# A change to a kernel

A Trainium2 kernel in Tile for eight cores. Each change is traced through the code before it is run; then its result is given, and at the end why.

## The inputs

From the reference program:

~~~python
D_MODEL = 2048
BATCH = 1
SEQ = 256
DEPTH = 1
CHUNK = 64
EPS = 1e-6
PLE_DIM = 256
POOL_WINDOWS = (2, 4, 8, 16)
POOL_WIDTH = D_MODEL // 2
POOL_GROUP_DIM = POOL_WIDTH // len(POOL_WINDOWS)
SGU_BLOCK = 128
SGU_GROUPS = 8
SGU_WIDTH = D_MODEL // 2
SGU_GROUP_DIM = SGU_WIDTH // SGU_GROUPS
N_IN = POOL_WIDTH + 2 * SGU_WIDTH
N_EXPERT_GROUPS = 4
EXPERTS_PER_GROUP = 8
N_EXPERTS = N_EXPERT_GROUPS * EXPERTS_PER_GROUP
TOP_K_EXPERT = 2
D_EXPERT = D_MODEL // 4
MOE_BLOCK_ROWS = 256
kernel_name = "hybrid_pool_sgu_hmoe_block"
~~~

The reference program's inputs, by name, type and shape, before any split over the cores:

~~~text
x: bfloat16 [1, 256, 2048]
p: bfloat16 [1, 1, 256, 256]
g_mix: bfloat16 [1, 2048]
w_in: bfloat16 [1, 2048, 3072]
w_pool: bfloat16 [1, 4, 256, 256]
pool_scale: bfloat16 [1, 1024]
w_branch_a: bfloat16 [1, 1024, 2048]
sgu_ln_g: bfloat16 [1, 1024]
sgu_ln_b: bfloat16 [1, 1024]
w_spatial: bfloat16 [1, 8, 128, 128]
b_spatial: bfloat16 [1, 8, 128]
w_branch_b: bfloat16 [1, 1024, 2048]
w_merge_gate: bfloat16 [1, 2048, 4096]
b_merge_gate: bfloat16 [1, 4096]
w_out: bfloat16 [1, 2048, 2048]
g_ffn: bfloat16 [1, 2048]
w_router_group: bfloat16 [1, 2048, 4]
b_router_group: bfloat16 [1, 4]
w_router_expert: bfloat16 [1, 4, 2048, 8]
b_router_expert: bfloat16 [1, 4, 8]
w_exp_gate: bfloat16 [1, 32, 2048, 512]
w_exp_up: bfloat16 [1, 32, 2048, 512]
w_exp_down: bfloat16 [1, 32, 512, 2048]
g_ple: bfloat16 [1, 2048]
w_ple_gate: bfloat16 [1, 2048, 2048]
b_ple_gate: bfloat16 [1, 2048]
w_ple_up: bfloat16 [1, 256, 2048]
g_final: bfloat16 [2048]
~~~

## The kernel

This version passes the check below. Parts that the changes do not touch are left out, as marked.

~~~python
import numpy as np
import concourse.bass as bass
from concourse import mybir
from concourse.masks import make_identity
BF = mybir.dt.bfloat16
FH = mybir.dt.float16
F32 = mybir.dt.float32
U32 = mybir.dt.uint32
ACT = mybir.ActivationFunctionType
OP = mybir.AluOpType
AX = mybir.AxisListType
ALL = ("core_a", "core_b", "hbm")
GROUPS = [list(range(8))]
D = 2048
EPS = 1e-6
SQD = float(D) ** 0.5
CAP = 64
COMPUTE = (mybir.EngineType.PE, mybir.EngineType.Activation, mybir.EngineType.DVE, mybir.EngineType.Pool)
CHUNKS = ((0, 512), (512, 512), (1024, 512), (1536, 256), (1792, 256))
def input_shard_spec():
    return {
        "w_branch_a": (None, None, ALL),
# ... lines 23 to 37 left out
    }
def _pool_tables():
    t = np.zeros((4, 256, 256), np.float32)
    for g, w in enumerate((2, 4, 8, 16)):
        for i in range(256):
            lo = max(0, i - w + 1)
            t[g, lo : i + 1, i] = 1.0 / min(i + 1, w)
            t[g, i, i] -= 1.0
    return t
def kernel(tc, ins, outs):
# ... lines 48 to 61 left out
    ):
        def ps(name, dt=F32):
            return psp.tile([128, 512 if dt == F32 else 1024], dt, name=name, tag="ps")
        mhalf = sb.tile([128, 2], F32, name="mhalf")
        nc.vector.memset(mhalf[:], -0.5)
        def rsqrt(dst, src, eps):
            w = dst.shape[1]
            nc.vector.tensor_scalar(dst, src, eps, None, OP.add)
            nc.gpsimd.tensor_tensor(dst, dst, mhalf[:, 0:w], OP.pow)
        pss = ps2.tile([128, 512], F32, name="pss")[:, 0:32]
        pz = [ps2.tile([128, 512], F32, name=f"pz{i}")[:, 0:256] for i in range(2)]
        def warm(n, after):
            for _ in range(n):
                tc.keep_in_program_order(
                    nc.tensor.matmul(pz[0], lhsT=after[:, 0:128], rhs=after, start=True, stop=True)
                )
        stA = sb.tile([128, 8, 4], F32, name="stA")
        agp = sb.tile([128, 8, 256], FH, name="agp", tag="c4", bufs=2)
        ags = sb.tile([128, 8, 256], FH, name="ags", tag="c4", bufs=2)
        awr = sb.tile([128, 8, 72], BF, name="awr")
        ax1 = sb.tile([128, 2, D], FH, name="ax1", tag="c8", bufs=2)
        agx = sb.tile([128, 8, 512], BF, name="agx", tag="c8", bufs=2)
        art = sb.tile([128, 2, 6], F32, name="art")
# ... lines 85 to 89 left out
        cc = front.__enter__()
        def gather(dst, src, sem, pat="R p f -> S p R f", **kw):
            inc = cc.remote_dma_broadcast_einops(dst, src, remote_sem=cc.sems[sem], repeat=pat, **kw)
            cc.wait_inc(cc.sems[sem], inc, acquire=[dst])
        def exchange(dst, src, sem, pat, **kw):
            inc = cc.remote_dma_broadcast_einops(dst, src, remote_sem=cc.sems[sem], rearrange=pat, **kw)
            cc.wait_inc(cc.sems[sem], inc, acquire=[dst])
        from concourse.mybir import DependencyClass, DependencyInfo, DependencyReason
        paced = []
        INFLIGHT = 4
        def load(dst, src, pace=True):
            d = nc.sync.dma_start(out=dst, in_=src)
            if pace:
                if len(paced) >= INFLIGHT:
                    tc.add_manual_dep(
                        d.ins,
                        paced[-INFLIGHT].ins.name,
                        DependencyInfo(DependencyClass.Sync, DependencyReason.DATA),
                        reason="bounded number of bulk loads in flight",
                    )
                paced.append(d)
            return d
        RING = 12
        def ring(name):
            return wp.tile([128, 16, 256], BF, name=name, tag="ring", bufs=RING)
        def pieces(dst, src, axis=1):
            n = dst.shape[axis] // 4
            for z in range(4):
                load(dst[:, z * n : z * n + n], src[:, z * n : z * n + n])
        rows = lambda ap: ap.rearrange("(r p) -> r p", p=128)
        vec = sb.tile([40, 128], BF, name="vec")
        nc.vector.memset(vec[:], 0.0)
        vg = sb.tile([32, 128], BF, name="vg")
        wsp = sb.tile([128, 128], BF, name="wsp")
# ... lines 124 to 131 left out
        xt = sb.tile([128, 2, D], BF, name="xt", tag="act8", bufs=2)
# ... lines 133 to 141 left out
        bt = sb.tile([128, 2, 256], FH, name="bt")
        xr = sb.tile([128, 512], BF, name="xr", tag="t1", bufs=4)
        wr = sb.tile([128, 2, 36], BF, name="wr")
        pt = sb.tile([128, 2, 256], BF, name="pt", tag="t1", bufs=4)
        wpu = sb.tile([128, 2, 256], BF, name="wpu", tag="t1", bufs=4)
        perm4 = sb.tile([128, 4], F32, name="perm4")
# ... lines 148 to 158 left out
            (vec[35:36, 4:36], ins["b_router_expert"][:, :, :].rearrange("a g e -> a (g e)")),
            (vg[0:16, :], rows(ins["g_ffn"][0])),
            (vg[16:32, :], rows(ins["g_ple"][0])),
            (wr[:, :, 0:4], ins["w_router_group"][0].rearrange("(m p) g -> p m g", p=128)),
        ]
        for m in range(2):
            small.append(
                (
                    wr[:, m, 4:36].rearrange("p (g e) -> p g e", g=4),
                    ins["w_router_expert"][0, :, m * 128 : (m + 1) * 128, :].rearrange("g p e -> p g e"),
                )
            )
        for j in range(4):
            small.append(
                (xr[j * 32 : (j + 1) * 32, :], ins["x"][0, bass.ds(pid_s * 32, 32), j * 512 : (j + 1) * 512])
            )
        small += [
            (perm4[:], sel_tab[:, :].rearrange("(c p) n -> p c n", p=128)[:, bass.ds(pid_s, 1)].squeeze(1)),
            (pt[:], ins["p"][0, 0].rearrange("(i p) n -> p i n", p=128)),
            (wpu[:], ins["w_ple_up"][0].rearrange("(k p) n -> p k n", p=128)),
        ]
        def some(n):
            for _ in range(min(n, len(small))):
                load(*small.pop(0), pace=False)
        some(3)
        wmg_d = ins["w_merge_gate"][0].rearrange("(j p) n -> p j n", p=128)
        wmg = [ring("wmg0"), ring("wmg1")]
        for q in range(2):
            for z in range(4):
                load(
                    wmg[q][:, z * 4 : z * 4 + 4, :],
                    wmg_d[:, z * 4 : z * 4 + 4, bass.ds(pid_s * 256 + 2048 * q, 256)],
                )
                some(1)
        wpl = sb.tile([128, 8, 256], BF, name="wpl")
        wab = ring("wab")
        wba, wbb = wab[:, 0:8, :], wab[:, 8:16, :]
        for dst, src in (
            (wpl[:], ins["w_pool"][0].rearrange("g (i p) n -> p (g i) n", p=128)),
            (wba, ins["w_branch_a"][0].rearrange("(k p) n -> p k n", p=128)),
            (wbb, ins["w_branch_b"][0].rearrange("(k p) n -> p k n", p=128)),
        ):
            for z in range(2):
                load(dst[:, z * 4 : z * 4 + 4], src[:, z * 4 : z * 4 + 4])
                some(1)
        wo = ring("wo")[:].rearrange("p a b -> p (a b)").rearrange("p (k n) -> p k n", n=D)
        for k in range(2):
            for z in range(2):
                load(
                    wo[:, k, z * 1024 : (z + 1) * 1024],
                    ins["w_out"][0, k * 128 : (k + 1) * 128, z * 1024 : (z + 1) * 1024],
                )
                some(1)
        some(9)
        wgd, wud, wdd = ins["w_exp_gate"][0], ins["w_exp_up"][0], ins["w_exp_down"][0]
        gu = [[[None] * 2 for _ in range(2)] for _ in range(4)]
        order = [
            (e, w, kh) for q in range(2) for kh in range(2) for w in range(2) for e in (2 * q, 2 * q + 1)
        ]
        def load_gu(e, w, kh):
            t = ring(f"gu{e}{w}{kh}")[:].rearrange("p a b -> p (a b)").rearrange("p (k n) -> p k n", n=512)
            pieces(t, (wgd, wud)[w][e, kh * 1024 : kh * 1024 + 1024].rearrange("(j p) n -> p j n", p=128))
            gu[e][w][kh] = t
        for o in order[:RING]:
            load_gu(*o)
        junkg = sb.tile([128, 2], F32, name="junkg")
        nc.scalar.activation(junkg[:], mhalf[:], ACT.Gelu_apprx_tanh)
        identf = sb.tile([128, 128], F32, name="identf")
        make_identity(nc, identf[:])
        ident = sb.tile([128, 128], BF, name="ident")
        nc.vector.tensor_copy(ident[:], identf[:])
        ones = sb.tile([128, 128], BF, name="ones")
        nc.vector.memset(ones[:], 1.0)
        onesf = sb.tile([128, 128], F32, name="onesf")
        nc.vector.memset(onesf[:], 1.0)
        ustr = sb.tile([128, 128], BF, name="ustr")
        nc.gpsimd.affine_select(
            out=ustr[:], in_=ones[:], compare_op=OP.is_gt, fill=0.0, base=0, pattern=[[1, 128]], channel_multiplier=-1
        )
        self32 = sb.tile([128, 2, 32], F32, name="self32")
        nc.vector.memset(self32[:], 0.0)
        sel = sb.tile([128, 2, 32], BF, name="sel")
        t32 = sb.tile([128, 32], F32, name="t32")
        for a in range(2):
            nc.vector.tensor_reduce(
                self32[:, a, a * 16 : a * 16 + 16], identf[:].rearrange("q (r p) -> q p r", p=16), AX.X, OP.add
            )
        nc.vector.tensor_copy(sel[:], self32[:])
        nc.vector.tensor_reduce(t32[:], identf[:].rearrange("q (j t) -> q t j", t=32), AX.X, OP.add)
        io64i = sb.tile([128, CAP], mybir.dt.int32, name="io64i")
        nc.gpsimd.iota(io64i[:], pattern=[[1, CAP]], base=0, channel_multiplier=0)
        io64 = sb.tile([128, CAP], F32, name="io64")
        nc.vector.tensor_copy(io64[:], io64i[:])
        iogi = sb.tile([128, 4, 8], mybir.dt.int32, name="iogi")
        nc.gpsimd.iota(iogi[:], pattern=[[1, 4], [0, 8]], base=0, channel_multiplier=0)
        iog = sb.tile([128, 32], F32, name="iog")
        nc.vector.tensor_copy(iog[:], iogi[:].rearrange("p a b -> p (a b)"))
        pgm = ps("pgm", BF)
        nc.tensor.transpose(pgm[:, 0:16], vec[0:16, :], ident[0:16, 0:16])
        gmixT = sb.tile([128, 16], F32, name="gmixT")
        nc.vector.tensor_scalar(gmixT[:], pgm[:, 0:16], SQD, None, OP.mult)
        hT = sb.tile([128, 16, 256], FH, name="hT", tag="act8", bufs=2)
        for jj in range(4):
            pT = ps("pT", BF)
            for j4 in range(4):
                j = jj * 4 + j4
                for i in range(2):
                    nc.tensor.transpose(
                        pT[:, j4 * 256 + i * 128 : j4 * 256 + i * 128 + 128], xt[:, i, j * 128 : (j + 1) * 128], ident[:]
                    )
            for j4 in range(4):
                j = jj * 4 + j4
                if j4 % 2:
                    nc.scalar.activation(
                        hT[:, j, :], pT[:, j4 * 256 : j4 * 256 + 256], ACT.Copy, scale=gmixT[:, j : j + 1]
                    )
                else:
                    nc.vector.tensor_scalar(
                        hT[:, j, :], pT[:, j4 * 256 : j4 * 256 + 256], gmixT[:, j : j + 1], None, OP.mult
                    )
        ssx4 = sb.tile([128, 2, 2], F32, name="ssx4")
        for hf in range(2):
            cols = slice(hf * 1024, hf * 1024 + 1024)
            junk = [sb.tile([128, 1024], BF, name="junk", tag="x2k", bufs=2) for _ in range(2)]
            nc.scalar.activation(junk[0][:], xt[:, 0, cols], ACT.Square, accum_out=ssx4[:, 0, hf : hf + 1])
            nc.vector.scalar_tensor_tensor(
                junk[1][:], xt[:, 1, cols], 1.0, xt[:, 1, cols], OP.mult, OP.mult, accum_out=ssx4[:, 1, hf : hf + 1]
            )
        ssx = sb.tile([128, 2], F32, name="ssx")
        nc.vector.tensor_reduce(ssx[:], ssx4[:], AX.X, OP.add)
        rsx = sb.tile([128, 2], F32, name="rsx")
        rsqrt(rsx[:], ssx[:], D * EPS)
        warm(18, hT[:, 8, :])
        gv = sb.tile([128, 2, 128], F32, name="gv", tag="j1", bufs=2)
        st = sb.tile([128, 2, 2], F32, name="st")
        asb = sb.tile([128, 2, 128], FH, name="asb")
        junk3 = sb.tile([128, 128], F32, name="junk3")
# ... lines 296 to 310 left out
        dg = sb.tile([128, 2, 128], F32, name="dg", tag="j1", bufs=2)
# ... lines 312 to 314 left out
        rxb = sb.tile([128, 256], F32, name="rxb")
        nc.vector.tensor_copy(rxb[:], prx[:, 0:256])
        pvec = ps("pvec", BF)
        nc.tensor.transpose(pvec[:, 0:40], vec[:], ident[0:40, 0:40])
        vt = sb.tile([128, 40], F32, name="vt")
        nc.vector.tensor_copy(vt[:], pvec[:, 0:40])
        lngT, lnbT = vt[:, 16:17], vt[:, 17:18]
        pscT = lambda k: vt[:, 18 + k : 19 + k]
        bmgh = sb.tile([128, 4], F32, name="bmgh")
        nc.vector.tensor_scalar(bmgh[:], vt[:, 36:40], 0.5, None, OP.mult)
        def row_bcast(dst, r):
            nc.tensor.matmul(
                dst, lhsT=ident[0:40, r : r + 1].to_broadcast([40, 128]), rhs=vec[:], start=True, stop=True
            )
        nc.vector.memset(wsp[0:64, 64:128], 0.0)
        pws = ps("pws", BF)
        nc.tensor.transpose(pws[:, 0:128], wsp[:], ident[:])
        wsT = sb.tile([128, 128], BF, name="wsT")
        nc.vector.tensor_copy(wsT[:], pws[:, 0:128])
        pbb = ps("pbb")
        nc.tensor.matmul(pbb[:, 0:128], lhsT=ones[:], rhs=wsT[:], start=True, stop=True)
        row_bcast(pbb[:, 128:256], 34)
        bsb = sb.tile([128, 128], F32, name="bsb")
        nc.vector.tensor_copy(bsb[:], pbb[:, 128:256])
        BB = sb.tile([128, 128], F32, name="BB")
# ... lines 340 to 343 left out
        poolT = sb.tile([128, 256], FH, name="poolT")
# ... lines 345 to 349 left out
        uT = sb.tile([128, 256], F32, name="uT")
        nc.vector.tensor_tensor(uT[:], pu[:, 0:256], rxb[:], OP.mult)
        nc.scalar.activation(uT[:], uT[:], ACT.Gelu_apprx_tanh)
        stS = sb.tile([128, 4], F32, name="stS")
        nc.vector.tensor_reduce(stS[:], stA[:].rearrange("p r f -> p f r"), AX.X, OP.add)
        mus = sb.tile([128, 2, 2], F32, name="mus")
        nc.vector.tensor_scalar(mus[:], stS[:].rearrange("p (i s) -> p i s", s=2), 1.0 / 1024, None, OP.mult)
        var = sb.tile([128, 2], F32, name="var")
        nc.vector.tensor_tensor(var[:], mus[:, :, 0], mus[:, :, 0], OP.mult)
        nc.vector.tensor_tensor(var[:], mus[:, :, 1], var[:], OP.subtract)
        nc.vector.tensor_scalar(var[:], var[:], 0.0, None, OP.max)
        rsv = sb.tile([128, 2], F32, name="rsv")
        rsqrt(rsv[:], var[:], EPS)
        vn = sb.tile([128, 2, 128], FH, name="vn")
# ... lines 364 to 367 left out
        sg1 = sb.tile([128, 256], F32, name="sg1", tag="j1", bufs=2)
        sguT = sb.tile([128, 256], FH, name="sguT")
# ... lines 370 to 375 left out
        gt = sb.tile([128, 4, 256], FH, name="gt")
        for q in range(4):
# ... lines 378 to 386 left out
            zg = sb.tile([128, 256], F32, name="zg", tag="j1", bufs=2)
            nc.vector.tensor_tensor(zg[:], pg[:, 0:256], rxb[:], OP.mult)
            nc.scalar.activation(gt[:, q, :], zg[:], ACT.Tanh, bias=bmgh[:, q : q + 1], scale=0.5)
        ypT = sb.tile([128, 8, 256], FH, name="ypT", tag="act8", bufs=2)
# ... lines 391 to 405 left out
        mt = sb.tile([128, 2, 2, 128], FH, name="mt", tag="t1", bufs=4)
        ta = sb.tile([128, 2, 256], F32, name="ta", tag="f2", bufs=3)
        tb = sb.tile([128, 2, 256], F32, name="tb", tag="f2", bufs=3)
        for (w, src, t, q0) in ((wba, ypT, ta, 0), (wbb, ags, tb, 2)):
            py = ps("py")
# ... lines 411 to 434 left out
        part = sb.tile([128, 2, D], FH, name="part", tag="act8", bufs=2)
# ... lines 436 to 456 left out
        rb = sb.tile([128, 640], F32, name="rb")
# ... lines 458 to 465 left out
        pgv = ps("pgv", BF)
        nc.tensor.transpose(pgv[:, 0:32], vg[:], ident[0:32, 0:32])
        gT = sb.tile([128, 32], F32, name="gT")
        nc.vector.tensor_scalar(gT[:], pgv[:, 0:32], SQD, None, OP.mult)
        gffnT, gpleT = gT[:, 0:16], gT[:, 16:32]
        spread = sb.tile([16, 4, 4, 32], BF, name="spread")
        nc.vector.tensor_copy(
            spread[:],
            ident[0:16, 0:16].rearrange("r (j c) -> r c j", c=4).unsqueeze(3).to_broadcast([16, 4, 4, 32]),
        )
        pgb = ps("pgb")
# ... lines 477 to 484 left out
        gffnb = sb.tile([128, 512], F32, name="gffnb")
        nc.vector.tensor_scalar(gffnb[:], pgb[:], SQD, None, OP.mult)
        wrg = sb.tile([128, 16, 36], F32, name="wrg")
# ... lines 488 to 494 left out
        for kk in range(2):
            for i in range(2):
                nc.tensor.transpose(
                    ppT[:, kk * 256 + i * 128 : kk * 256 + i * 128 + 128], pt[:, i, kk * 128 : (kk + 1) * 128], ident[:]
                )
        pTs = sb.tile([128, 2, 256], BF, name="pTs", tag="t1", bufs=4)
# ... lines 501 to 511 left out
        pup = sb.tile([128, 512], F32, name="pup")
# ... lines 513 to 523 left out
        x1 = sb.tile([128, 512], F32, name="x1")
        nc.vector.scalar_tensor_tensor(x1[:], px1[:], 0.5, xr[:], OP.mult, OP.add)
        xg = sb.tile([128, 512], BF, name="xg", tag="t1", bufs=4)
        nc.vector.tensor_tensor(xg[:], x1[:], gffnb[:], OP.mult)
        gather(agx[:], xg[:], 5, "R (q p) f -> S (R p) q f", sizes={"q": 8})
        ssp = sb.tile([128, 1], F32, name="ssp")
        junk4 = sb.tile([128, 512], F32, name="junk4", tag="f2", bufs=3)
# ... lines 531 to 533 left out
        x1T = sb.tile([128, 16, 32], F32, name="x1T")
# ... lines 535 to 542 left out
        rt = sb.tile([32, 6], F32, name="rt")
        nc.vector.memset(rt[:], 0.0)
        rs1 = rt[:, 0:1]
        nc.vector.tensor_scalar(rs1, plg[0:32, 64:65], D * EPS, None, OP.add)
        nc.gpsimd.tensor_tensor(rs1, rs1, mhalf[0:32, 0:1], OP.pow)
        lgt = sb.tile([32, 40], F32, name="lgt")
        nc.vector.memset(lgt[:], -1e30)
        gm = sb.tile([32, 8], F32, name="gm")
        gi = sb.tile([32, 8], U32, name="gi")
        gif = sb.tile([32, 1], F32, name="gif")
        ngm = sb.tile([32, 1], F32, name="ngm")
        gs = sb.tile([32, 1], F32, name="gs")
        pen = sb.tile([32, 32], F32, name="pen")
        em = sb.tile([32, 8], F32, name="em")
        ei = sb.tile([32, 8], U32, name="ei")
        junk5 = sb.tile([32, 4], F32, name="junk5")
        ed = sb.tile([32, 1], F32, name="ed")
        nc.vector.scalar_tensor_tensor(lgt[:, 0:4], plg[0:32, 0:4], rs1, rbias[0:32, 0:4], OP.mult, OP.add)
        nc.vector.scalar_tensor_tensor(lgt[:, 8:40], plg[0:32, 4:36], rs1, rbias[0:32, 4:36], OP.mult, OP.add)
        nc.vector.max(gm[:], lgt[:, 0:8])
        nc.vector.max_index(gi[:], gm[:], lgt[:, 0:8])
        nc.vector.tensor_scalar(ngm[:], gm[:, 0:1], -1.0, None, OP.mult)
        nc.scalar.activation(junk5[:], lgt[:, 0:4], ACT.Exp, bias=ngm[:], accum_out=gs[:])
        nc.vector.tensor_copy(gif[:], gi[:, 0:1])
        nc.vector.tensor_scalar(pen[:], iog[0:32, :], gif[:], -1e30, OP.not_equal, OP.mult)
        nc.vector.tensor_tensor(pen[:], pen[:], lgt[:, 8:40], OP.add)
        nc.vector.max(em[:], pen[:])
        nc.vector.max_index(ei[:], em[:], pen[:])
        nc.vector.tensor_copy(rt[:, 1:3], ei[:, 0:2])
        nc.vector.tensor_tensor(ed[:], em[:, 1:2], em[:, 0:1], OP.subtract)
        nc.scalar.activation(ed[:], ed[:], ACT.Exp)
        nc.vector.scalar_tensor_tensor(rt[:, 3:4], ed[:], 1.0, gs[:], OP.add, OP.mult)
        nc.vector.reciprocal(rt[:, 3:4], rt[:, 3:4])
        nc.vector.tensor_tensor(rt[:, 4:5], rt[:, 3:4], ed[:], OP.mult)
        gather(art[:], rt[:], 6, "R (a p) f -> S (R p) a f", sizes={"a": 2})
        front.__exit__(None, None, None)
        rsh, eif, wts = art[:, :, 0], art[:, :, 1:3], art[:, :, 3:5]
        m12 = sb.tile([128, 2, 2, 4], F32, name="m12")
        for i in range(2):
            for s in range(2):
                nc.vector.tensor_scalar(m12[:, i, s, :], perm4[:], eif[:, i, s : s + 1], None, OP.is_equal)
        msel = sb.tile([128, 2, 4], BF, name="msel")
        nc.vector.tensor_tensor(msel[:], m12[:, :, 0, :], m12[:, :, 1, :], OP.add)
        ppos = ps("ppos")
        nc.tensor.matmul(ppos[:, 0:4], lhsT=ustr[:], rhs=msel[:, 0, :], start=True, stop=True)
        nc.tensor.matmul(ppos[:, 4:8], lhsT=ones[:], rhs=msel[:, 0, :], start=True, stop=False)
        nc.tensor.matmul(ppos[:, 4:8], lhsT=ustr[:], rhs=msel[:, 1, :], start=False, stop=True)
        pos = sb.tile([128, 2, 4], F32, name="pos")
        nc.vector.tensor_copy(pos[:].rearrange("p a b -> p (a b)"), ppos[:, 0:8])
        mrs = sb.tile([128, 2, 4], F32, name="mrs")
        wsel = sb.tile([128, 2, 4], F32, name="wsel")
        for i in range(2):
            nc.vector.tensor_scalar(mrs[:, i, :], msel[:, i, :], art[:, i, 0:1], None, OP.mult)
            nc.vector.tensor_scalar(wsel[:, i, :], m12[:, i, 0, :], wts[:, i, 0:1], None, OP.mult)
            nc.vector.scalar_tensor_tensor(
                wsel[:, i, :], m12[:, i, 1, :], wts[:, i, 1:2], wsel[:, i, :], OP.mult, OP.add
            )
        P = sb.tile([128, 2, 4 * CAP], BF, name="P")
        W = sb.tile([128, 2, 4 * CAP], BF, name="W")
        for (t, v) in ((P, mrs), (W, wsel)):
            for i in range(2):
                for e in range(4):
                    nc.vector.tensor_scalar(
                        t[:, i, e * CAP : (e + 1) * CAP], io64[:], pos[:, i, e : e + 1], v[:, i, e : e + 1], OP.is_equal, OP.mult
                    )
        XT = sb.tile([128, 16, 256], BF, name="XT", tag="act8", bufs=2)
        for r in range(8):
            pX = ps("pX")
            for m in range(2):
                j, c = divmod(2 * r + m, 4)
                for i in range(2):
                    nc.tensor.matmul(
                        pX[:, m * 256 : (m + 1) * 256],
                        lhsT=agx[:, 2 * j + i, c * 128 : (c + 1) * 128],
                        rhs=P[:, i, :],
                        start=(i == 0),
                        stop=(i == 1),
                    )
            dst = XT[:, 2 * r : 2 * r + 2, :].rearrange("p a b -> p (a b)")
            if r % 2:
                nc.scalar.copy(dst, pX[:])
            else:
                nc.vector.tensor_copy(dst, pX[:])
        oh = sb.tile([128, 2, 2, 32], BF, name="oh", tag="x2g", bufs=2)
        for i in range(2):
            for s in range(2):
                nc.vector.tensor_scalar(oh[:, i, s, :], io64i[:, 0:32], eif[:, i, s : s + 1], None, OP.is_equal)
        pcn = ps("pcn")
        for i in range(2):
            for s in range(2):
                nc.tensor.matmul(
                    pcn[:, 0:32], lhsT=ones[:], rhs=oh[:, i, s, :], start=(i + s == 0), stop=(i + s == 2)
                )
        cmax = sb.tile([1, 1], F32, name="cmax")
        cmaxi = sb.tile([1, 1], mybir.dt.int32, name="cmaxi")
        nc.vector.tensor_reduce(cmax[:], pcn[0:1, 0:32], AX.X, OP.max)
        nc.vector.tensor_copy(cmaxi[:], cmax[:])
        fullest = nc.values_load(cmaxi[0:1, 0:1], engines=COMPUTE, min_val=0, max_val=256)
        with tc.If(fullest > CAP, preferred_fallthrough_block=False):
            wov = sb.tile([128, 2, 4], F32, name="wov")
            nc.vector.scalar_tensor_tensor(
                wov[:].rearrange("p a b -> p (a b)"),
                pos[:].rearrange("p a b -> p (a b)"),
                float(CAP),
                wsel[:].rearrange("p a b -> p (a b)"),
                OP.is_ge,
                OP.mult,
            )
            dgr = sb.tile([128, 2, 128], BF, name="dgr", tag="t1", bufs=4)
            for i in range(2):
                nc.vector.tensor_scalar(dgr[:, i, :], identf[:], art[:, i, 0:1], None, OP.mult)
            h2T = sb.tile([128, 16, 256], BF, name="h2T", tag="act8", bufs=2)
            for k in range(16):
                j, c = divmod(k, 4)
                ph = ps("ph")
                for i in range(2):
                    nc.tensor.matmul(
                        ph[:, i * 128 : (i + 1) * 128],
                        lhsT=agx[:, 2 * j + i, c * 128 : (c + 1) * 128],
                        rhs=dgr[:, i, :],
                        start=True,
                        stop=True,
                    )
                nc.vector.tensor_copy(h2T[:, k, :], ph[:, 0:256])
            ohT = sb.tile([128, 4, 4, 256], BF, name="ohT", tag="c8", bufs=2)
            for e in range(4):
                acc = [ps(f"og{i}") for i in range(4)]
                for kb in range(4):
                    for w, src in ((0, wgd), (1, wud)):
                        wt_ = sb.tile([128, 4, 512], BF, name="owt", tag="c4", bufs=2)
                        nc.gpsimd.dma_start(
                            out=wt_[:], in_=src[e, kb * 512 : kb * 512 + 512].rearrange("(j p) n -> p j n", p=128)
                        )
                        for k4 in range(4):
                            for i in range(2):
                                nc.tensor.matmul(
                                    acc[2 * w + i][:],
                                    lhsT=h2T[:, kb * 4 + k4, i * 128 : (i + 1) * 128],
                                    rhs=wt_[:, k4, :],
                                    start=(kb == 0 and k4 == 0),
                                    stop=(kb == 3 and k4 == 3),
                                )
                for i in range(2):
                    osil = sb.tile([128, 512], F32, name="osil", tag="f2", bufs=3)
                    ohid = sb.tile([128, 512], BF, name="ohid", tag="t1", bufs=4)
                    nc.scalar.activation(osil[:], acc[i][:], ACT.Silu)
                    nc.vector.tensor_tensor(osil[:], osil[:], acc[2 + i][:], OP.mult)
                    nc.vector.tensor_scalar(ohid[:], osil[:], wov[:, i, e : e + 1], None, OP.mult)
                    pot = ps("pot", BF)
                    for j in range(4):
                        nc.tensor.transpose(
                            pot[:, j * 128 : (j + 1) * 128], ohid[:, j * 128 : (j + 1) * 128], ident[:]
                        )
                    nc.vector.tensor_copy(
                        ohT[:, e, :, i * 128 : (i + 1) * 128], pot[:, 0:512].rearrange("p (j t) -> p j t", j=4)
                    )
            ov = h2T[:].rearrange("p k t -> p (k t)").rearrange("p (r k t) -> p r k t", r=8, k=16)
            for n in range(4):
                acc = [ps(f"od{i}") for i in range(4)]
                for e in range(4):
                    wt_ = sb.tile([128, 4, 512], BF, name="owd", tag="c4", bufs=2)
                    nc.gpsimd.dma_start(
                        out=wt_[:], in_=wdd[e].rearrange("(j p) n -> p j n", p=128)[:, :, n * 512 : (n + 1) * 512]
                    )
                    for b in range(4):
                        for j in range(4):
                            nc.tensor.matmul(
                                acc[b][:, 0:256],
                                lhsT=wt_[:, j, b * 128 : (b + 1) * 128],
                                rhs=ohT[:, e, j, :],
                                start=(e == 0 and j == 0),
                                stop=(e == 3 and j == 3),
                            )
                for b in range(4):
                    for a in range(2):
                        nc.vector.tensor_copy(
                            ov[:, :, n * 4 + b, a * 16 : a * 16 + 16],
                            acc[b][:, a * 128 : (a + 1) * 128].rearrange("p (r t) -> p r t", r=8),
                        )
            with tc.collective(replica_groups=GROUPS, shared_outs=[agx[:]], sems=1) as cc:
                exchange(agx[:], ov.rearrange("p r k t -> p r (k t)"), 0, "R p S f -> S p R f")
            for r in range(8):
                nc.vector.tensor_tensor(
                    x1T[:].rearrange("p k t -> p (k t)"), x1T[:].rearrange("p k t -> p (k t)"), agx[:, r, :], OP.add
                )
        for o in order[RING:]:
            load_gu(*o)
        wdn, pair = [], []
        for lo, wd in CHUNKS:
            if lo % 512 == 0:
                pair = [
                    ring(f"d{lo}{q}")[:].rearrange("p a b -> p (a b)").rearrange("p (c h k n) -> p c h k n", h=2, k=4, n=wd)
                    for q in range(2)
                ]
            ts = [t[:, (lo % 512) // wd] for t in pair]
            for q in range(2):
                for hh in range(2):
                    for z in range(0, 4, 2048 // 2 // wd):
                        zs = slice(z, z + 2048 // 2 // wd)
                        load(
                            ts[q][:, hh, zs],
                            wdd[2 * q + hh].rearrange("(j p) n -> p j n", p=128)[:, zs, lo : lo + wd],
                        )
            wdn.append(ts)
        wpg = ring("wpg")
        pieces(wpg, ins["w_ple_gate"][0].rearrange("(k p) n -> p k n", p=128))
        a2a = [sb.tile([128, 2048], BF, name=f"a2a{z}", tag="c4", bufs=2) for z in range(2)]
        ag2 = sb.tile([128, 4096], BF, name="ag2", tag="c8", bufs=2)
        ssA = sb.tile([128, 8, 32], F32, name="ssA")
        ax2 = sb.tile([128, 8, 64], F32, name="ax2")
        ag3 = sb.tile([128, 2, 8, 129], U32, name="ag3", tag="c8", bufs=2)
        tail = tc.collective(
            replica_groups=GROUPS,
            shared_outs=[a2a[0][:], a2a[1][:], ag2[:], ssA[:], ax2[:], ag3[:]],
            sems=2 * len(CHUNKS) + 5,
        )
        cc = tail.__enter__()
        pS = ps("pS", BF)
        for q in range(2):
            for i in range(2):
                nc.tensor.transpose(
                    pS[:, q * 256 + i * 128 : q * 256 + i * 128 + 128], W[:, i, q * 128 : (q + 1) * 128], ident[:]
                )
        S = sb.tile([128, 2, 256], BF, name="S")
        for a in range(2):
            nc.vector.tensor_copy(
                S[:].rearrange("p q (r a t) -> p q r a t", r=8, a=2)[:, :, :, a, :],
                pS[:, 0:512].rearrange("p (q a r t) -> p q a r t", q=2, a=2, r=8)[:, :, a],
            )
        hid = sb.tile([128, 2, 512], BF, name="hid")
        hidT = sb.tile([128, 2, 4, 128], BF, name="hidT")
        sil = sb.tile([128, 512], F32, name="sil", tag="f2", bufs=3)
        for q in range(2):
            pgt, put = ps("pgt"), ps("put")
            for kh, w, pt_ in ((0, 0, pgt), (0, 1, put), (1, 0, pgt), (1, 1, put)):
                for k in range(kh * 8, kh * 8 + 8):
                    for hh in range(2):
                        e = 2 * q + hh
                        nc.tensor.matmul(
                            pt_[64 * hh : 64 * hh + 64, :],
                            lhsT=XT[:, k, e * CAP : (e + 1) * CAP],
                            rhs=gu[e][w][k // 8][:, k % 8, :],
                            start=(k == 0),
                            stop=(k == 15),
                        )
            nc.scalar.activation(sil[:], pgt[:], ACT.Silu)
            nc.vector.tensor_tensor(hid[:, q, :], sil[:], put[:], OP.mult)
            phT = ps("phT", BF)
            for j in range(4):
                nc.tensor.transpose(phT[:, j * 128 : (j + 1) * 128], hid[:, q, j * 128 : (j + 1) * 128], ident[:])
            nc.vector.tensor_copy(hidT[:, q].rearrange("p a b -> p (a b)"), phT[:, 0:512])
        x2T = sb.tile([128, 16, 32], F32, name="x2T")
        last = len(CHUNKS) - 1
        def landing(t, n):
            lo, wd = CHUNKS[n]
            lo = lo * 2 % t.shape[1]
            return t[:, lo : lo + 2 * wd].rearrange("p (r f) -> p r f", r=8)
        def combine(n):
            lo, wd = CHUNKS[n]
            nk = wd // 128
            ks = slice(lo // 128, lo // 128 + nk)
            src = landing(a2a[lo // 1024], n)
            pacc = ps("pacc")
            for r in range(8):
                nc.tensor.matmul(
                    pacc[:, 0 : nk * 32], lhsT=ident[:], rhs=src[:, r, :], start=(r == 0), stop=(r == 7)
                )
            nc.vector.tensor_tensor(
                x2T[:, ks, :], pacc[:, 0 : nk * 32].rearrange("p (k t) -> p k t", k=nk), x1T[:, ks, :], OP.add
            )
            x2g = sb.tile([128, 4, 32], BF, name="x2g", tag="x2g", bufs=2)
            nc.vector.tensor_tensor(
                x2g[:, 0:nk, :], x2T[:, ks, :], gpleT[:, ks].unsqueeze(2).to_broadcast([128, nk, 32]), OP.mult
            )
            gather(landing(ag2, n), x2g[:, 0:nk, :].rearrange("p k t -> p (k t)"), len(CHUNKS) + n)
            sq2 = sb.tile([128, 4, 32], BF, name="sq2", tag="sq2", bufs=2)
            nc.scalar.activation(sq2[:, 0:nk, :], x2T[:, ks, :], ACT.Square)
            for k in range(nk):
                nc.tensor.matmul(
                    pss, lhsT=ones[:], rhs=sq2[:, k, :], start=(n == 0 and k == 0), stop=(n == last and k == nk - 1)
                )
        def regroup(n):
            lo, wd = CHUNKS[n]
            nk = wd // 128
            t = a2a[lo // 1024]
            lo = lo * 2 % t.shape[1]
            x2k[n] = t[:, lo : lo + 2 * wd].rearrange("p (k t) -> p k t", k=nk)
            tc.keep_in_program_order(
                nc.vector.tensor_copy(
                    x2k[n].rearrange("p k (r t) -> p r k t", r=8),
                    landing(ag2, n).rearrange("p r (k t) -> p r k t", k=nk),
                )
            )
        def gate(n):
            lo, wd = CHUNKS[n]
            nk = wd // 128
            for i in range(2):
                for k in range(nk):
                    mm = nc.tensor.matmul(
                        pz[i],
                        lhsT=x2k[n][:, k, i * 128 : (i + 1) * 128],
                        rhs=wpg[:, lo // 128 + k, :],
                        start=(n == 0 and k == 0),
                        stop=(n == last and k == nk - 1),
                    )
                    tc.keep_in_program_order(mm)
        x2k = {}
        for n, (lo, wd) in enumerate(CHUNKS):
            nk, hw = wd // 128, wd // 2
            y = sb.tile([128, 2, 512], BF, name="y", tag="y", bufs=2)
            mo = sb.tile([128, 8, 128], BF, name="mo", tag="mo", bufs=2)
            mov = mo[:].rearrange("p r f -> p (r f)")[:, 0 : 2 * wd].rearrange("p (r k t) -> p r k t", r=8, t=32)
            for q in range(2):
                pyd = ps("pyd")
                for j in range(4):
                    for hh in range(2):
                        nc.tensor.matmul(
                            pyd[64 * hh : 64 * hh + 64, 0:wd],
                            lhsT=hidT[:, q, j, 64 * hh : 64 * hh + 64],
                            rhs=wdn[n][q][:, hh, j, :],
                            start=(j == 0),
                            stop=(j == 3),
# ... lines 865 to 890 left out
        ss2 = sb.tile([128, 32], F32, name="ss2")
# ... lines 892 to 909 left out
        rs2 = sb.tile([128, 2], F32, name="rs2")
# ... lines 911 to 913 left out
        x2c = sb.tile([128, 2, 256], F32, name="x2c", tag="f2", bufs=3)
# ... lines 915 to 925 left out
        x2 = sb.tile([128, 512], F32, name="x2", tag="f2", bufs=3)
        nc.scalar.copy(x2[:], px2[:])
        zt = sb.tile([128, 512], F32, name="zt", tag="f2", bufs=3)
        x3 = sb.tile([128, 512], F32, name="x3", tag="f2", bufs=3)
        x3g = sb.tile([128, 2, 129], U32, name="x3g")
        junk6 = sb.tile([128, 256], F32, name="junk6", tag="j1", bufs=2)
# ... lines 932 to 943 left out
        rs3 = sb.tile([128, 2], F32, name="rs3")
        ot = sb.tile([128, 2, D], BF, name="ot", tag="act8", bufs=2)
        for i in range(2):
            nc.vector.tensor_reduce(
                rs3[:, i : i + 1], ag3[:, i][:, :, 128:129].bitcast(F32).rearrange("p r f -> p f r"), AX.X, OP.add
            )
            rsqrt(rs3[:, i : i + 1], rs3[:, i : i + 1], D * EPS)
# ... lines 951 to 965 left out
~~~

## The check

Each version is built for the chip and then run in the instruction-level simulator with its race detector on. The run must end, and the outputs must be finite and agree with the reference within bounds. A version can fail by a data race, a semaphore race, a deadlock, NaN or inf, wrong values, a read of memory that it has not written, or a refusal by the build. The simulator fills memory that was never written with NaN and refuses most reads of bytes that still belong to an earlier tile. Tile gives a tile its slot at its first write; tiles of one tag take their slots in the order in which the code first writes them, while other ready work may be reordered; a deadlock over slots is found when the kernel is built.

## Change 1, to the kernel above

~~~diff
--- before.py
+++ after.py
@@ -219,7 +219,7 @@
             t = ring(f"gu{e}{w}{kh}")[:].rearrange("p a b -> p (a b)").rearrange("p (k n) -> p k n", n=512)
             pieces(t, (wgd, wud)[w][e, kh * 1024 : kh * 1024 + 1024].rearrange("(j p) n -> p j n", p=128))
             gu[e][w][kh] = t
-        for o in order[:RING]:
+        for o in order:
             load_gu(*o)
         junkg = sb.tile([128, 2], F32, name="junkg")
         nc.scalar.activation(junkg[:], mhalf[:], ACT.Gelu_apprx_tanh)
@@ -605,6 +605,20 @@
                     nc.vector.tensor_scalar(
                         t[:, i, e * CAP : (e + 1) * CAP], io64[:], pos[:, i, e : e + 1], v[:, i, e : e + 1], OP.is_equal, OP.mult
                     )
+        oh = sb.tile([128, 2, 2, 32], BF, name="oh", tag="x2g", bufs=2)
+        for i in range(2):
+            for s in range(2):
+                nc.gpsimd.tensor_scalar(oh[:, i, s, :], io64i[:, 0:32], eif[:, i, s : s + 1], None, OP.is_equal)
+        pcn = ps("pcn")
+        for i in range(2):
+            for s in range(2):
+                nc.tensor.matmul(
+                    pcn[:, 0:32], lhsT=ones[:], rhs=oh[:, i, s, :], start=(i + s == 0), stop=(i + s == 2)
+                )
+        cmax = sb.tile([1, 1], F32, name="cmax")
+        cmaxi = sb.tile([1, 1], mybir.dt.int32, name="cmaxi")
+        nc.vector.tensor_reduce(cmax[:], pcn[0:1, 0:32], AX.X, OP.max)
+        nc.vector.tensor_copy(cmaxi[:], cmax[:])
         XT = sb.tile([128, 16, 256], BF, name="XT", tag="act8", bufs=2)
         for r in range(8):
             pX = ps("pX")
@@ -623,21 +637,42 @@
                 nc.scalar.copy(dst, pX[:])
             else:
                 nc.vector.tensor_copy(dst, pX[:])
-        oh = sb.tile([128, 2, 2, 32], BF, name="oh", tag="x2g", bufs=2)
-        for i in range(2):
-            for s in range(2):
-                nc.vector.tensor_scalar(oh[:, i, s, :], io64i[:, 0:32], eif[:, i, s : s + 1], None, OP.is_equal)
-        pcn = ps("pcn")
-        for i in range(2):
-            for s in range(2):
-                nc.tensor.matmul(
-                    pcn[:, 0:32], lhsT=ones[:], rhs=oh[:, i, s, :], start=(i + s == 0), stop=(i + s == 2)
-                )
-        cmax = sb.tile([1, 1], F32, name="cmax")
-        cmaxi = sb.tile([1, 1], mybir.dt.int32, name="cmaxi")
-        nc.vector.tensor_reduce(cmax[:], pcn[0:1, 0:32], AX.X, OP.max)
-        nc.vector.tensor_copy(cmaxi[:], cmax[:])
-        fullest = nc.values_load(cmaxi[0:1, 0:1], engines=COMPUTE, min_val=0, max_val=256)
+        pS = ps("pS", BF)
+        for q in range(2):
+            for i in range(2):
+                nc.tensor.transpose(
+                    pS[:, q * 256 + i * 128 : q * 256 + i * 128 + 128], W[:, i, q * 128 : (q + 1) * 128], ident[:]
+                )
+        S = sb.tile([128, 2, 256], BF, name="S")
+        for a in range(2):
+            nc.vector.tensor_copy(
+                S[:].rearrange("p q (r a t) -> p q r a t", r=8, a=2)[:, :, :, a, :],
+                pS[:, 0:512].rearrange("p (q a r t) -> p q a r t", q=2, a=2, r=8)[:, :, a],
+            )
+        hid = sb.tile([128, 2, 512], BF, name="hid")
+        hidT = sb.tile([128, 2, 4, 128], BF, name="hidT")
+        sil = sb.tile([128, 512], F32, name="sil", tag="f2", bufs=3)
+        def hidden(q):
+            pgt, put = ps("pgt"), ps("put")
+            for kh, w, pt_ in ((0, 0, pgt), (0, 1, put), (1, 0, pgt), (1, 1, put)):
+                for k in range(kh * 8, kh * 8 + 8):
+                    for hh in range(2):
+                        e = 2 * q + hh
+                        nc.tensor.matmul(
+                            pt_[64 * hh : 64 * hh + 64, :],
+                            lhsT=XT[:, k, e * CAP : (e + 1) * CAP],
+                            rhs=gu[e][w][k // 8][:, k % 8, :],
+                            start=(k == 0),
+                            stop=(k == 15),
+                        )
+            nc.scalar.activation(sil[:], pgt[:], ACT.Silu)
+            nc.vector.tensor_tensor(hid[:, q, :], sil[:], put[:], OP.mult)
+            phT = ps("phT", BF)
+            for j in range(4):
+                nc.tensor.transpose(phT[:, j * 128 : (j + 1) * 128], hid[:, q, j * 128 : (j + 1) * 128], ident[:])
+            nc.vector.tensor_copy(hidT[:, q].rearrange("p a b -> p (a b)"), phT[:, 0:512])
+        hidden(0)
+        fullest = nc.values_load(cmaxi[0:1, 0:1], engines=COMPUTE, skip_runtime_bounds_check_because="a count of tokens")
         with tc.If(fullest > CAP, preferred_fallthrough_block=False):
             wov = sb.tile([128, 2, 4], F32, name="wov")
             nc.vector.scalar_tensor_tensor(
@@ -725,8 +760,6 @@
                 nc.vector.tensor_tensor(
                     x1T[:].rearrange("p k t -> p (k t)"), x1T[:].rearrange("p k t -> p (k t)"), agx[:, r, :], OP.add
                 )
-        for o in order[RING:]:
-            load_gu(*o)
         wdn, pair = [], []
         for lo, wd in CHUNKS:
             if lo % 512 == 0:
@@ -757,40 +790,7 @@
             sems=2 * len(CHUNKS) + 5,
         )
         cc = tail.__enter__()
-        pS = ps("pS", BF)
-        for q in range(2):
-            for i in range(2):
-                nc.tensor.transpose(
-                    pS[:, q * 256 + i * 128 : q * 256 + i * 128 + 128], W[:, i, q * 128 : (q + 1) * 128], ident[:]
-                )
-        S = sb.tile([128, 2, 256], BF, name="S")
-        for a in range(2):
-            nc.vector.tensor_copy(
-                S[:].rearrange("p q (r a t) -> p q r a t", r=8, a=2)[:, :, :, a, :],
-                pS[:, 0:512].rearrange("p (q a r t) -> p q a r t", q=2, a=2, r=8)[:, :, a],
-            )
-        hid = sb.tile([128, 2, 512], BF, name="hid")
-        hidT = sb.tile([128, 2, 4, 128], BF, name="hidT")
-        sil = sb.tile([128, 512], F32, name="sil", tag="f2", bufs=3)
-        for q in range(2):
-            pgt, put = ps("pgt"), ps("put")
-            for kh, w, pt_ in ((0, 0, pgt), (0, 1, put), (1, 0, pgt), (1, 1, put)):
-                for k in range(kh * 8, kh * 8 + 8):
-                    for hh in range(2):
-                        e = 2 * q + hh
-                        nc.tensor.matmul(
-                            pt_[64 * hh : 64 * hh + 64, :],
-                            lhsT=XT[:, k, e * CAP : (e + 1) * CAP],
-                            rhs=gu[e][w][k // 8][:, k % 8, :],
-                            start=(k == 0),
-                            stop=(k == 15),
-                        )
-            nc.scalar.activation(sil[:], pgt[:], ACT.Silu)
-            nc.vector.tensor_tensor(hid[:, q, :], sil[:], put[:], OP.mult)
-            phT = ps("phT", BF)
-            for j in range(4):
-                nc.tensor.transpose(phT[:, j * 128 : (j + 1) * 128], hid[:, q, j * 128 : (j + 1) * 128], ident[:])
-            nc.vector.tensor_copy(hidT[:, q].rearrange("p a b -> p (a b)"), phT[:, 0:512])
+        hidden(1)
         x2T = sb.tile([128, 16, 32], F32, name="x2T")
         last = len(CHUNKS) - 1
         def landing(t, n):
~~~

### Trace

1. Hunks, in order.
 - `for o in order:` issues all 16 `load_gu` calls early: tag `ring`, 12 slots, the SP queue.
 - The `oh`/`pcn`/`cmax`/`cmaxi` block moves above `XT`. The `oh` writes go from `nc.vector` to `nc.gpsimd`. Tags `x2g` and `ps`.
 - `pS`, `S`, `hid`, `hidT` and `sil` (tag `f2`) move above the `If`. `hidden(q)` is defined and `hidden(0)` runs there.
 - `values_load` drops `min_val`/`max_val` and takes `skip_runtime_bounds_check_because`.
 - The late `order[RING:]` loop and the old expert block go; `hidden(1)` follows `tail.__enter__()`.

2. Ring slots by hand. First writes: wva, wu_in, wmg0, wmg1, wab, wo are numbers 0 to 5; `order[0..5]` are 6 to 11 and fill the 12 slots. `order[6..11]` (12 to 17) need the first six released by the front's matmuls. The new early ones, `order[12..15]` (18 to 21), need four more slots.

3. Can those be released before the `If`? For q=0, `order` gives kh 0 (w 0: e 0,1; w 1: e 0,1), then kh 1: entries 0 to 7. `hidden(0)` reads `gu[e][w][k // 8]` with e = 0,1, both w and both kh: exactly those eight. Its first half (k 0 to 7 for both w) ends the use of entries 0 to 3. It needs none of entries 8 to 15. `hidden(0)` stands before the `If`, so loads 12 to 15 wait on work in front of the same branch. No cycle.

4. Pacing. `load` makes each bulk load wait for `paced[-INFLIGHT]`, always an earlier one. The sequence is unchanged: gu 0 to 15, the down chunks, `wpg`. Later ring tiles are 8 down tiles plus `wpg`, nine in all. Four fit where gu 4 to 7 were, the rest where gu 8 to 15 were, released by `hidden(1)`. The down matmuls come after `hidden(1)`, which does not need them. Closed.

5. Could a blocked gu load on SP hold a DMA that the front needs? The printed small loads stand in front of the gu loads. Other SP transfers in the left-out parts are not visible. A load waiting for a slot is placed only once its release can be placed, and other ready work may pass it, so this gives no cycle from the printed lines.

6. `sil` now lives across the `If`: written in `hidden(0)`, rewritten in `hidden(1)`. Inside, `osil` also has tag `f2`, 3 slots. Does the branch starve? One slot is held by `sil`; `ta`, `tb` and `junk4` are last used in the front. Two remain for 8 `osil` tiles, each dead after its `ohid` product. Slots come from a free pool, so the third `osil` takes a released one rather than waiting on `sil`. It fits.

7. PSUM tag `ps`; its count is in left-out lines. Which of these tiles live over the branch? `pcn` ends at the reduce, `pS` at the `S` copies, `pgt`/`put` at Silu and the product, `phT` at the `hidT` copy: all before the `If`. The branch peak, four `acc` plus `pot`, is unchanged. `hidden(0)` holds at most `pgt`, `put` and then `phT`, as earlier.

8. Other tags. `XT` held one `act8` slot over the branch before too; `h2T` gets the other. `oh` in `x2g` dies with `pcn`. No tile is added, so SBUF demand does not grow.

9. Accumulation. `pcn` runs (0,0) start, (0,1), (1,0), and (1,1) with stop; only the first clears bits. In `pgt`, hh 0 and hh 1 write partitions 0-63 and 64-127, different quadrants, so each start clears only its own. Unchanged code.

10. The Pool write: SBUF output, int32 `io64i` and `[128,1]` fp32 scalar from `art`, all SBUF, no PSUM. `io64i` comes from a Pool iota, every core its own partitions; `art` is acquired by gather 6, and the tracker orders it. Values up to 31 are exact. PE reads `oh` across engines with a generated wait. The Trainium skill does not say that Pool refuses this comparison.

11. `cmaxi` is written before `values_load`. Counts are at most 256 by construction, so skipping the runtime check changes nothing in `fullest > CAP`. Whether absent bounds are accepted is builder behaviour not shown. All eight cores count the same gathered `art`, so they branch alike and the inner exchange matches.

12. Names after the branch: `S` and `hidT[:, 0]` are written before it, unconditionally; the branch touches neither of them. `hidden(1)` reads `gu` entries 8 to 15, all loaded. `sil` reuse is an ordinary tracked write after read.

13. Weighing. No fault was found. The riskiest access is the early gu load into a slot of entries 0 to 3, closed by `hidden(0)` standing before the `If`; next are `sil` beside `osil`, and the Pool comparison. A pass is expected.

Verdict before the run: it passes the check (chance of passing: 80 in 100).

### Result

The version deadlocked.

~~~text
concourse.bass_interp.DeadlockException: Deadlock detected!
Tile osil_1166 (needed by I-1010, BassTileConditionalBlock from kernel.py::676) is waiting for a slot of tag 'f2' of pool 'sb' (bufs=3); only 1 of that tag's slots is held (by sil_929), but this control-flow block can't start until as many are free as its body uses.
Tile d10240_1874 (needed by I-1876, InstDMACopy from kernel.py::101) is waiting for a slot of tag 'ring' of pool 'wp' (bufs=12); all of that tag's slots are held by d00_1854, d01_1855, d5120_1864, d5121_1865, gu200_229, gu201_249, gu210_239, gu211_259, gu300_234, gu301_254, gu310_244, gu311_264.
If the tiles on a line above must be live at the same time, raise bufs= for their tag or give some of them another tag.
Core 0, ins I-1880, InstDMACopy from kernel.py::101 deadlocked waiting for instruction I-1876, InstDMACopy from kernel.py::101 to complete in instruction I-1880
Core 0, ins I-1881, InstDMACopy from kernel.py::101 deadlocked waiting for instruction I-1877, InstDMACopy from kernel.py::101 to complete in instruction I-1881
Core 0, ins I-1887, InstDMACopy from kernel.py::101 deadlocked waiting for instruction I-1880, InstDMACopy fro
~~~

## Trying a fix

The message's first line says that the conditional block cannot start: its body needs slots of tag `f2` (3), and `sil_929` holds one. The body writes `osil` eight times, two per expert, and the block must find free at its start as many slots as the body uses; two evidently are not enough. Step 6 instead counted the two slots left as reusable. The moved single `sil` tile sets this off: `hidden(0)` writes it before the `If`, and `hidden(1)` rewrites it after, so no release falls between. The `ring` line follows: `gu200` to `gu311` are eight of the 12 holders, and only `hidden(1)`, behind the block, reads them. A repair must end the tile's life before the branch. Creating it in each call does so without new space; `pgt`, `put` and `phT` are already per call.

~~~diff
--- before.py
+++ after.py
@@ -652,6 +652,6 @@
         hid = sb.tile([128, 2, 512], BF, name="hid")
         hidT = sb.tile([128, 2, 4, 128], BF, name="hidT")
-        sil = sb.tile([128, 512], F32, name="sil", tag="f2", bufs=3)
         def hidden(q):
+            sil = sb.tile([128, 512], F32, name="sil", tag="f2", bufs=3)
             pgt, put = ps("pgt"), ps("put")
             for kh, w, pt_ in ((0, 0, pgt), (0, 1, put), (1, 0, pgt), (1, 1, put)):
~~~

The first `sil` dies at the product into `hid[:, 0, :]`, before the branch, so all three `f2` slots can be free when the block starts. `hidden(1)` then takes a new one after it and releases its eight `ring` tiles, which lets `d10240` load. `hid` and `hidT` have their own tags, and the space total is unchanged. The remaining risk is a fault that the deadlock hid: the comparison on Pool, or a `ps` slot held over the block. Chance of passing: 86 in 100.

The patched version passed the check.

The run confirms the cure: the block starts and both `hidden` calls run, with the early loads, the Pool comparison and `hidden(0)` before the `If` all kept. The patch gives nothing up. Its cause reads "(3)" as the block's demand, but the message's 3 is `bufs=3`; that all three are wanted is inferred. Its sentence that a repair must end the tile's life before the branch is also too strict: the message names a larger `bufs=` or another tag as well, though whether it fits is not shown. It does not prove the hunks singly, and the patched version was not run on a chip. No other printed place needs mending.

## Why change 1 failed

The deciding rule is the message's own: a control-flow block "can't start until as many are free as its body uses". With two slots free it did not start, so by inference the body asks for all three. The `If` waited for the tile's release, the release for `hidden(1)`, and `hidden(1)` for the `If`. Before the change `sil` was created and first written after the `If`, so no `f2` tile shown spanned the branch.

On a chip. The build stops while the instructions are being ordered, so no program exists and nothing reaches a chip.

The trace in hindsight. Step 6 went wrong where it closed with "Slots come from a free pool, so the third `osil` takes a released one rather than waiting on `sil`. It fits." That looks only at slots handed out one by one inside the body, while this control-flow block can't start until as many are free as its body uses.

Step 12 called the reuse of `sil` "an ordinary tracked write after read", missing that this reuse keeps the slot held past the branch. Step 8 compared the number of tiles, while the change altered a lifetime. The ring arithmetic of steps 3 and 4 stands, but the part in step 4 presumes that `hidden(1)` is reached. The Pool comparison of step 10 is also in the patched version, which passed.

To carry over. When work moves ahead of a Tile `If`, list each tile written before it and still to be used inside or after it, and check that its tag still leaves free at the block's start every slot that the body uses for tiles first written inside it, not merely one that the body could recycle.
